# A change to a kernel

A Trainium2 kernel in raw Bass. Each change is traced through the code before it is run; then its result is given, and at the end why.

## The inputs

From the reference program:

~~~python
D_MODEL = 1024
BATCH = 1
SEQ = 512
DEPTH = 1
N_Q_HEADS = 16
N_KV_HEADS = 4
HEAD_DIM = 64
WINDOW = 128
ATTN_BLOCK = 128
ATTN_Q = N_Q_HEADS * HEAD_DIM
ATTN_KV = N_KV_HEADS * HEAD_DIM
SSM_EXPAND = 2
D_INNER = SSM_EXPAND * D_MODEL
SSM_HEAD_DIM = 64
N_SSM_HEADS = D_INNER // SSM_HEAD_DIM
N_SSM_GROUPS = 4
HEADS_PER_GROUP = N_SSM_HEADS // N_SSM_GROUPS
D_STATE = 128
CONV_WIDTH = 4
CHUNK = 128
CONV_DIM = D_INNER + 2 * N_SSM_GROUPS * D_STATE
OFF_Q = 0
OFF_K = OFF_Q + ATTN_Q
OFF_V = OFF_K + ATTN_KV
OFF_Z = OFF_V + ATTN_KV
OFF_XBC = OFF_Z + D_INNER
OFF_DT = OFF_XBC + CONV_DIM
OFF_GA = OFF_DT + N_SSM_HEADS
OFF_GS = OFF_GA + D_MODEL
D_IN_PROJ = OFF_GS + D_MODEL
D_FF = 2816
FFN_RES_WEIGHT = 0.5
LN_EPS = 1e-5
RMS_EPS = 1e-5
DEEPNORM_ALPHA = (2.0 * DEPTH) ** 0.25
DEEPNORM_BETA = (8.0 * DEPTH) ** -0.25
_first_inputs = first_inputs
_narrow_inputs = first_inputs
SB_HEADS = 8
SB_HEAD_DIM = 64
SB_WIDTH = SB_HEADS * SB_HEAD_DIM
SB_BLOCK = 128
def setup_inputs(seed=0):
    out = dict(first_inputs(seed))
    for name, value in second_inputs(seed + 1).items():
        if name != "x":
            out[name + "_2"] = value
    for name, value in third_inputs(seed + 2).items():
        if name != "x":
            out[name + "_3"] = value
    return out
def setup_inputs(seed=0):
    import zlib
    import numpy as np
    out = dict(_drawn_inputs(seed))
    spreads = {}
    factors = {'mix_post_g_2': 2.881, 'norm2_g_3': 3.502}
    for name, (base, spread) in spreads.items():
        noise = np.random.default_rng([zlib.crc32(name.encode()), seed]).standard_normal(out[name].shape)
        drawn = base * np.exp(spread * noise) if base else spread * noise
        out[name] = jnp.asarray(drawn.astype(out[name].dtype))
    for name, factor in factors.items():
        out[name] = (out[name] * factor).astype(out[name].dtype)
    return out
~~~

## The kernel

This version passes the check below. Parts that the changes do not touch are left out, as marked.

~~~python
import numpy as np
import concourse.bass as bass
import concourse.mybir as mybir
from contextlib import ExitStack
F32 = mybir.dt.float32
F32R = mybir.dt.float32r
ALU = mybir.AluOpType
ACT = mybir.ActivationFunctionType
AX = mybir.AxisListType
MUL, ADD, SUB, MAX, MIN = ALU.mult, ALU.add, ALU.subtract, ALU.max, ALU.min
SLOT = 1024
NSLOT = 4
# ... lines 13 to 26 left out
    at, n = {}, 0
# ... lines 28 to 62 left out
def const_layout():
    out, sizes = {}, []
    for g, c in enumerate(constants()):
# ... lines 66 to 78 left out
class Flag:
    def __init__(self, b, name, owner):
        self.b, self.name, self.owner, self.n = b, name, owner, 0
        self.kept = None
# ... lines 83 to 87 left out
    def up(self, *key):
        self.n += 1
        self.b.newest[self.owner] = (self, self.n)
        if key:
            assert (self.name, key) not in self.b.counts, (self.name, key)
            self.b.counts[self.name, key] = self.n
        return self.sem, 1
    def at(self, *key):
        known = self.b.known
        return self.sem, 1 if known is None else known[self.name, key]
    def now(self):
        return self.sem, self.n
class Group:
    def __init__(self, b, name):
        self.pe = Flag(b, f"{name}_banks", "pe")
        self.act = Flag(b, f"{name}_scalar", "act")
        self.dve = Flag(b, f"{name}_vector", "dve")
        self.pool = Flag(b, f"{name}_pool", "pool")
        for f in (self.pe, self.act, self.dve, self.pool):
            b.flags[f.name] = f
class Bank:
    def __init__(self, ap, emptied):
        self.ap, self.emptied = ap, emptied
class Area:
    def __init__(self, b, at):
        self.b, self.at = b, at
    def take(self, name, *shape, dtype=F32):
        n = 1
        for s in shape:
            n *= s
        assert self.at + n <= FLOATS, (name, self.at + n)
        self.b.n_tensors += 1
        t = self.b.nc.alloc_sbuf_tensor_at(f"{name}_{self.b.n_tensors}", [128, n], dtype,
                                           offset=ORIGIN + 4 * self.at, align_bytes=4)
        self.at += n
        a = t[:, :]
        if len(shape) == 2:
            return a.rearrange("p (a b) -> p a b", a=shape[0])
        if len(shape) == 3:
            return a.rearrange("p (a b c) -> p a b c", a=shape[0], b=shape[1])
        if len(shape) == 4:
            return a.rearrange("p (a b c d) -> p a b c d", a=shape[0], b=shape[1], c=shape[2])
        return a
# ... lines 131 to 135 left out
def in_turns(programs):
    programs = list(programs)
    while programs:
        programs = [g for g in programs if next(g, "end") != "end"]
class Chunk:
    def __init__(self, name, rows, cols, free):
        self.name, self.rows, self.cols, self.free = name, rows, cols, free
        self.K, self.n = len(rows), sum(c[1] for c in cols)
        assert self.K * self.n <= SLOT, (name, self.K, self.n)
def down_rows(n, first=0):
    return [[(k * 128, 128)] for k in range(first, first + n)]
class Halves:
    def __init__(self, high, low):
        self.high, self.low = high, low
    def cut(self, s):
        return Halves(lambda k: self.high(k)[:, s], lambda k: self.low(k)[:, s])
class Builder:
    def __init__(self, nc, ctx, io, out, known):
        self.nc, self.ctx, self.io = nc, ctx, io
        self.out = out.rearrange("(t p) f -> p t f", p=128)
        self.known, self.counts, self.newest, self.flags = known, {}, {}, {}
        self.n_tensors = 0
        self.banks = [ctx.enter_context(nc.psum_tensor(f"bank{i}", [128, 512], F32))[:, :]
                      for i in range(8)]
        self.bank_n, self.emptied, self.bk, self.held = 0, [()] * 8, {}, {}
        self.chunks, self.ids, self.places, self.plan, self.woff = [], {}, {}, [], 0
        self.ring_sem = [ctx.enter_context(nc.semaphore(f"s_ring{i}")) for i in range(NSLOT)]
        self.loads = {}
        self.out_sem = ctx.enter_context(nc.semaphore("s_out"))
        a = self.base = Area(self, 0)
        self.slots = [a.take("ring", SLOT) for _ in range(NSLOT)]
        self.cl, self.csize = const_layout()
        self.cx = {0: a.take("const", self.csize[0])}
        self.colat, self.ncol = col_at()
        self.colt = a.take("cols", self.ncol)
        self.X = a.take("X", 4, 1024)
        self.XH = a.take("x_high", 8, 512, dtype=F32R)
        self.XL = a.take("x_low", 8, 512, dtype=F32R)
        self.UH = [a.take("w_high", SLOT, dtype=F32R) for _ in range(NU)]
        self.UL = [a.take("w_low", SLOT, dtype=F32R) for _ in range(NU)]
        self.units, self.unit_of, self.n_high, self.n_low = [], {}, 0, 0
        self.small = a.take("small", 256)
        self.MOD, self.GN, self.cond = a.take("MOD", 48), a.take("GN", 2, 8), a.take("cond", 8)
        self.ident = self.const("ident")
        self.split = Group(self, "split")
        self.x = Halves(lambda k: self.XH[:, k, :], lambda k: self.XL[:, k, :])
    def chunk(self, key, name, rows, cols, free):
        self.ids[key] = len(self.chunks)
        self.chunks.append(Chunk(name, rows, cols, free))
    def place(self, ch):
        k = str((ch.name, ch.rows, ch.cols))
        if k not in self.places:
            self.places[k] = self.woff
            self.plan.append((ch.name, ch.rows, ch.cols))
            self.woff += 128 * ch.K * ch.n
        return self.places[k]
    def unit(self, key, name, rows, cols, used):
        i = self.unit_of[key] = len(self.units)
        self.units.append((key, used))
        self.chunk(key, name, rows, cols, lambda: self.split.dve.at("low", i))
    def halves(self, key):
        i, ch = self.unit_of[key] % NU, self.chunks[self.ids[key]]
        return [u[i][:, 0:ch.K * ch.n].rearrange("p (k n) -> p k n", k=ch.K) for u in (self.UH, self.UL)]
    def slot(self, key):
        c = self.ids[key]
        return self.slots[c % NSLOT][:, 0:self.chunks[c].K * self.chunks[c].n]
    def w(self, key):
        c = self.ids[key]
        ch = self.chunks[c]
        return self.slots[c % NSLOT][:, 0:ch.K * ch.n].rearrange("p (k n) -> p k n", k=ch.K)
# ... lines 206 to 216 left out
    def bank(self, key, *emptied, hold=False):
        while self.bank_n % 8 in self.held.values():
            self.bank_n += 1
        i = self.bank_n % 8
        self.bank_n += 1
        if hold:
            self.held[key] = i
        b = Bank(self.banks[i], self.emptied[i])
        self.emptied[i] = emptied
        assert key not in self.bk, key
        self.bk[key] = b.ap
        return b
    def drop(self, key):
        del self.held[key]
# ... lines 231 to 236 left out
        at = [self.known["sealed", stage, o] for o in ("pe", "act", "dve", "pool")]
# ... lines 238 to 259 left out
    at = sum(b.csize[:g])
    b.nc.gpsimd.dma_start(b.cx[g], b.io["consts"][:, at:at + b.csize[g]]).then_inc(b.load_sem(f"const{g}"), 16)
def sync_weights(b):
    sp = b.nc.sync
    for c, ch in enumerate(b.chunks):
        if c >= NSLOT:
            sp.wait_ge(*b.chunks[c - NSLOT].free())
        at, n = b.place(ch), 128 * ch.K * ch.n
        src = b.io["W"][at:at + n].rearrange("(p n) -> p n", p=128)
        sp.dma_start(b.slots[c % NSLOT][:, 0:ch.K * ch.n], src).then_inc(b.ring_sem[c % NSLOT], 16)
def scalar_ahead(b, key):
    ac = b.nc.scalar
    while b.n_high <= min(b.unit_of[key] + AHEAD, len(b.units) - 1):
        i = b.n_high
        u = b.units[i][0]
        src = b.slot(u)
        ac.wait_ge(*b.loaded(u))
        if i >= NU:
            ac.wait_ge(*b.units[i - NU][1]())
        ac.activation(b.UH[i % NU][:, 0:src.shape[1]], src, ACT.Copy).then_inc(*b.split.act.up("high", i))
        b.n_high += 1
def vector_ahead(b, key):
    dv = b.nc.vector
    while b.n_low <= min(b.unit_of[key] + AHEAD, len(b.units) - 1):
        i = b.n_low
        src = b.slot(b.units[i][0])
        n = src.shape[1]
        dv.wait_ge(*b.split.act.at("high", i))
        dv.tensor_tensor(b.UL[i % NU][:, 0:n], src, b.UH[i % NU][:, 0:n].bitcast(F32),
                         SUB).then_inc(*b.split.dve.up("low", i))
# ... lines 290 to 311 stand in the diff
        for r in ready(t):
            pe.wait_ge(*r)
    for key, bank in zip(keys, banks):
        if half == 0:
            for e in bank.emptied:
                pe.wait_ge(*e)
        tensor_tile(b, g, key, [key], 0, b.x.cut(s), bank.ap[:, s], signal=half == 1)
def rows_units(b, g, tag, name, cols):
    n = sum(c[1] for c in cols)
    per = min(SLOT // n, 8)
    for q, k in enumerate(range(0, 8, per)):
# ... lines 323 to 325 left out
def tensor_rows(b, g, tag, x, bank_of):
    pe, k, banks = b.nc.tensor, 0, []
    while k < 8:
        u = (tag, "w", k)
        tensor_await(b, u)
        wh, wl = b.halves(u)
        n, per = wh.shape[2], wh.shape[1]
        for q in range(per):
            for t in range(4):
# ... lines 335 to 339 left out
                out, xh, xl = banks[t].ap[:, 0:n], x.high(k + q)[:, s], x.low(k + q)[:, s]
                pe.matmul(out, xh, wl[:, q, :], start=k + q == 0, stop=False)
                pe.matmul(out, xl, wh[:, q, :], start=False, stop=False)
                i = pe.matmul(out, xh, wh[:, q, :], start=False, stop=k + q == 7)
# ... lines 344 to 348 left out
class Down:
    def __init__(self, b, area, tag, nk, src, units=4):
        self.tag, self.nk, self.src, self.n = tag, nk, src, units
        self.H = [area.take(f"{tag}_in", 2, 256, dtype=F32R) for _ in range(units)]
    def used(self, g, i):
        p, k = i // self.nk, i % self.nk
        return g.pe.at(self.tag, "row", 2 * p + 1, 1) if k == self.nk - 1 else g.pe.at(self.tag, "part", i)
# ... lines 356 to 358 left out
def scalar_down_part(b, g, d, i, ready):
# ... lines 360 to 366 left out
    ac.activation(d.H[i % d.n][:, 0, :], d.src(k)[:, 256 * p:256 * p + 256], ACT.Copy).then_inc(*g.act.up("in_high", d.tag, i))
# ... lines 368 to 381 left out
def vector_down(b, g, d, p):
    for k in range(d.nk):
# ... lines 384 to 386 left out
        vector_ahead(b, (d.tag, i))
        yield k
def tensor_down(b, g, d, p, emptied):
    pe = b.nc.tensor
    banks = {(t, h): b.bank((d.tag, t, h), emptied(t, h)) for t in (2 * p, 2 * p + 1) for h in range(2)}
    for k in range(d.nk):
        i = p * d.nk + k
        u = d.H[i % d.n]
        wh, wl = b.halves((d.tag, i))
        pe.wait_ge(*g.dve.at("in_low", d.tag, i))
        tensor_await(b, (d.tag, i))
        for t in (2 * p, 2 * p + 1):
            s = slice(128 * (t % 2), 128 * (t % 2) + 128)
            for h in range(2):
# ... lines 401 to 404 left out
                pe.matmul(out, u[:, 0, s], wl[:, 0, c], start=k == 0, stop=False)
                pe.matmul(out, u[:, 1, s], wh[:, 0, c], start=False, stop=False)
                x = pe.matmul(out, u[:, 0, s], wh[:, 0, c], start=False, stop=k == d.nk - 1)
                if k == d.nk - 1:
                    x.then_inc(*g.pe.up(d.tag, "row", t, h))
        if k < d.nk - 1:
            x.then_inc(*g.pe.up(d.tag, "part", i))
        yield k
def tensor_turn_rows(b, g, tag, t, src, nk, emptied):
    pe = b.nc.tensor
    for k0 in range(0, nk, 4):
        bank = b.bank(("turn", tag, t, k0), *emptied(t, k0))
        for e in bank.emptied:
            pe.wait_ge(*e)
        for k in range(k0, k0 + 4):
            x = pe.transpose(bank.ap[:, (k - k0) * 128:(k - k0 + 1) * 128], src(k), b.ident)
        x.then_inc(*g.pe.up("turn", tag, t, k0))
def four(ap):
    return ap.rearrange("p (k c) -> p k c", k=4)
def scalar_turned(b, g, tag, t, high, nk=4):
    ac, s = b.nc.scalar, slice(t * 128, t * 128 + 128)
    for k0 in range(0, nk, 4):
        ac.wait_ge(*g.pe.at("turn", tag, t, k0))
        ac.activation(high[:, k0:k0 + 4, s], four(b.bk["turn", tag, t, k0]), ACT.Copy).then_inc(*g.act.up("turned", tag, t, k0))
def vector_turned(b, g, tag, t, high, low, nk=4):
    dv, s = b.nc.vector, slice(t * 128, t * 128 + 128)
    for k0 in range(0, nk, 4):
        dv.wait_ge(*g.act.at("turned", tag, t, k0))
        dv.tensor_tensor(low[:, k0:k0 + 4, s], four(b.bk["turn", tag, t, k0]), high[:, k0:k0 + 4, s].bitcast(F32),
                         SUB).then_inc(*g.dve.up("turned", tag, t, k0))
def vector_root_of(b, f, out, var, eps, scale, key):
    b.nc.vector.tensor_scalar(out, var, scale, eps, MUL, ADD).then_inc(*f.up(*key))
class Ada:
    def __init__(self, b):
        self.g = Group(b, "ada")
# ... lines 440 to 464 left out
    bank = b.bank(("ada", i), a.g.dve.at("mod", i))
# ... lines 466 to 497 left out
def vector_norm_apply(b, g, t, G, rows):
# ... lines 499 to 505 left out
    for e in rows:
# ... lines 507 to 515 left out
def gpsimd_norm_shift(b, g, t, G, rows):
    x = b.X[:, t, :]
    for e in rows:
# ... lines 519 to 523 left out
class XTurn:
    def __init__(self, g, tag):
        self.g, self.tag = g, tag
def tensor_x_turn(b, s, t):
    b.nc.tensor.wait_ge(*normed(s.g, t))
    tensor_turn_rows(b, s.g, s.tag, t, lambda k: b.X[:, t, k * 128:(k + 1) * 128], 8,
                     lambda t, k0: [s.g.dve.at("turned", s.tag, t, k0)])
# ... lines 531 to 536 left out
class Ffn:
    def __init__(self, b, ada, tag, pre, norm, ada_from):
        self.tag, self.pre, self.norm, self.ada, self.ada_from = tag, pre, norm, ada, ada_from
        self.g = Group(b, tag)
        a = Area(b, b.base.at)
        self.hid = a.take(f"{tag}_hid", 22, 512)
        self.gate = [a.take(f"{tag}_gate", 512) for _ in range(3)]
        self.acc = [a.take(f"{tag}_ada", 512) for _ in range(2)]
        self.G = a.take(f"{tag}_norm", 2, 1024)
        self.down = Down(b, a, f"{tag}d", 22, lambda k: self.hid[:, k, :])
        self.end = a.at
        self.order = [(what, j) for i in range(11) for what in range(2) for j in (2 * i, 2 * i + 1)]
        self.turn = XTurn(self.g, f"{tag}x")
def ffn_units(b, s):
    for m, (what, j) in enumerate(s.order):
# ... lines 552 to 566 left out
        bank = b.bank((tag, m), ffn_emptied(s, m))
# ... lines 568 to 575 left out
def scalar_ffn(b, s):
    ac, g = b.nc.scalar, s.g
    for m, (what, j) in enumerate(s.order):
        scalar_ahead(b, (s.tag, m))
        if what == 0:
# ... lines 581 to 583 left out
            ac.activation(s.gate[j % 3], b.bk[s.tag, m], ACT.Silu).then_inc(*g.act.up("silu", j))
def hid_ready(s):
    return lambda k: [s.g.dve.at("hid", k)]
def vector_ffn(b, s):
    dv, g = b.nc.vector, s.g
    for m, (what, j) in enumerate(s.order):
        vector_ahead(b, (s.tag, m))
        if what == 1:
            dv.wait_ge(*g.pe.at(s.tag, m))
            dv.wait_ge(*g.act.at("silu", j))
            dv.tensor_tensor(s.hid[:, j, :], b.bk[s.tag, m], s.gate[j % 3], MUL).then_inc(*g.dve.up("hid", j))
# ... lines 595 to 605 left out
def gpsimd_ffn(b, s, ready):
    gp, g = b.nc.gpsimd, s.g
    for i, what in enumerate("gb"):
# ... lines 609 to 612 left out
            gp.wait_ge(*r)
        gp.tensor_scalar(b.X[:, t, :], b.X[:, t, :], ALPHA, None, MUL).then_inc(*g.pool.up("alpha", t))
    for t in range(3):
        gpsimd_norm_shift(b, g, t, s.G, ffn_rows(b, s))
# ... lines 617 to 624 stand in the diff
        nk = len(self.rows)
        if nk == 4:
            return [(self.tag, "y", m - m % 2)], m % 2
        return [(self.tag, "y", m, k) for k in range(0, nk, 8)], 0
GATES = 4
def gate_units(b, s, m0, then=None):
    for m in range(m0, min(m0 + GATES, 8)):
        b.unit((s.tag, "g", m), s.wname, down_rows(8), [(s.goff + 128 * m, 128)], lambda m=m: s.g.pe.at(s.tag, "g", m))
        if then and m == m0 + AHEAD - 1:
# ... lines 634 to 641 stand in the diff
        for k in range(0, nk, 8) if nk > 4 else ():
            b.unit((s.tag, "y", m, k), s.bname, s.rows[k:k + 8], [(128 * m, 128)],
                   (lambda m=m: s.g.pe.at(s.tag, "y", m)) if k + 8 == nk else (lambda m=m: s.g.pe.at("part", s.tag, "y", m)))
def tensor_gates(b, s, m0, m1):
    pe = b.nc.tensor
    for m in range(m0, m1):
        bank = b.bank((s.tag, "g", m), s.g.act.at("sigmoid", s.tag, m))
        for e in bank.emptied:
            pe.wait_ge(*e)
        tensor_tile(b, s.g, (s.tag, "g", m), [(s.tag, "g", m)], 0, b.x, bank.ap)
# ... lines 652 to 658 stand in the diff
        bank = b.bank((s.tag, "y", m), s.g.dve.at("gated", s.tag, m))
        for e in bank.emptied:
            pe.wait_ge(*e)
        units, j = s.y_units(m)
        tensor_tile(b, s.g, (s.tag, "y", m), units, j, s.y, bank.ap)
def scalar_gates(b, s, m0, m1):
    ac, n = b.nc.scalar, len(s.gs)
    for m in range(m0, m1):
        scalar_ahead(b, (s.tag, "g", m))
        ac.wait_ge(*s.g.pe.at(s.tag, "g", m))
# ... lines 669 to 677 stand in the diff
def vector_gates(b, s, m0, m1):
    for m in range(m0, m1):
        vector_ahead(b, (s.tag, "g", m))
# ... lines 681 to 687 stand in the diff
        dv.wait_ge(*s.g.pe.at(s.tag, "y", m))
        dv.wait_ge(*s.g.act.at("sigmoid", s.tag, m))
        if s.ms and m >= len(s.ms):
            dv.wait_ge(*s.g.pool.at("merged", s.tag, m - len(s.ms)))
        out = s.ms[m % len(s.ms)] if s.ms else s.merged[:, m, :]
        dv.tensor_tensor(out, b.bk[s.tag, "y", m], s.gs[m % len(s.gs)], MUL).then_inc(*s.g.dve.up("gated", s.tag, m))
def gpsimd_branch(b, s):
    gp = b.nc.gpsimd
    for m in range(8):
        gp.wait_ge(*s.g.dve.at("gated", s.tag, m))
        gp.tensor_tensor(s.merged[:, m, :], s.merged[:, m, :], s.ms[m % len(s.ms)], ADD).then_inc(
            *s.g.pool.up("merged", s.tag, m))
def merged_ready(s):
    return lambda k: [s.g.pool.at("merged", s.tag, k)]
# ... lines 702 to 729 left out
class Mix1:
    def __init__(self, b):
        a = Area(b, b.base.at)
        self.merged = a.take("m1_merged", 8, 512)
        self.dtb, self.al, self.dsk = (a.take(f"m1_{n}", 32) for n in ("dt_bias", "a_log", "d_skip"))
        at = a.at
# ... lines 736 to 742 left out
        self.S = [a.take("a1_s", 2, 256) for _ in range(5)]
        self.PT = [a.take("a1_pt", 4, 128) for _ in range(3)]
        self.sm = [a.take("a1_sm", 16) for _ in range(5)]
        self.YH = a.take("a1_yh", 8, 512, dtype=F32R)
        self.YL = a.take("a1_yl", 8, 512, dtype=F32R)
# ... lines 748 to 754 stand in the diff
        self.XS = a.take("m1_xs", 4, 2048)
        after_xs = a.at
        self.BT = a.take("m1_bt", 4, 512)
# ... lines 758 to 762 left out
        at = a.at
# ... lines 764 to 783 left out
        self.bs = Branch(self.gb, "bs1", "w_in", OGS, "w_ssm_branch", down_rows(16),
                         Halves(lambda k: self.YXH[:, :, k * 128:(k + 1) * 128], lambda k: self.YXL[:, :, k * 128:(k + 1) * 128]),
                         self.merged, [a.take("bs1_gate", 512) for _ in range(4)],
# ... lines 787 to 789 left out
        self.down = Down(b, a, "o1", 8, lambda k: self.merged[:, k, :], 3)
        self.turn = XTurn(self.gw, "x2")
def mix1_units(b, s):
    for m, (lo, hi) in enumerate(PAIRS1):
# ... lines 794 to 797 left out
    branch_units(b, s.ba)
# ... lines 799 to 803 left out
    gate_units(b, s.bs, 0)
# ... lines 805 to 813 left out
        bank = b.bank(("q1", m), g.act.at("q", m))
# ... lines 815 to 818 left out
        bank = b.bank(("k1", m), g.dve.at("k", m))
# ... lines 820 to 827 left out
def vector_rows_ahead(b, tag):
    for k in range(8):
        if (tag, "w", k) in b.unit_of:
            vector_ahead(b, (tag, "w", k))
def scalar_qkv1(b, s):
    ac, g = b.nc.scalar, s.gq
    for m in range(8):
        scalar_ahead(b, ("q1", m))
        ac.wait_ge(*g.pe.at("q1", m))
        ac.activation(s.QT[:, m, :], b.bk["q1", m], ACT.Copy, scale=0.125).then_inc(*g.act.up("q", m))
# ... lines 838 to 840 left out
def vector_qkv1(b, s):
# ... lines 842 to 845 left out
    for m in range(8):
        vector_ahead(b, ("q1", m))
    for m in range(2):
        vector_ahead(b, ("k1", m))
# ... lines 850 to 863 left out
        gp.dma_start(dst, b.io[n].partition_broadcast(128)).then_inc(b.load_sem(n), 16)
    gp.memset(s.KP, 0.0).then_inc(*g.pool.up("k_zero"))
    gp.memset(s.VP[:, :, :, 64:128], 0.0).then_inc(*g.pool.up("v_zero"))
def tensor_att1(b, s):
# ... lines 868 to 874 stand in the diff
            bank = b.bank(("ao1", i), g.dve.at("out", i))
            for e in bank.emptied:
                pe.wait_ge(*e)
            pe.wait_ge(*g.act.at("turned", i))
            q0 = 0 if n else 1
            parts = [(h, q) for h in range(2) for q in range(q0, 2)]
            for h, q in parts:
# ... lines 882 to 887 stand in the diff
            bank = b.bank(("t1", i), g.act.at("turned", i))
            for e in bank.emptied:
                pe.wait_ge(*e)
            pe.wait_ge(*g.dve.at("probs", i))
            for h in range(2):
                for q in range(0 if n else 1, 2):
                    x = pe.transpose(bank.ap[:, (2 * h + q) * 128:(2 * h + q + 1) * 128],
                                     s.S[i % 5][:, h, q * 128:(q + 1) * 128], b.ident)
# ... lines 896 to 908 left out
def vector_att1(b, s):
    dv, g, f = b.nc.vector, s.ga, s.ga.dve
    band = b.const("band")
    dv.wait_ge(*b.arrived("const1"))
# ... lines 913 to 918 stand in the diff
            dv.wait_ge(*g.pe.at("out", i))
            dv.tensor_copy(s.YH[:, j, n * 128:(n + 1) * 128], b.bk["ao1", i][:, 0:128]).then_inc(*f.up("high", i))
            dv.wait_ge(*f.at("high", i))
            dv.tensor_tensor(s.YL[:, j, n * 128:(n + 1) * 128], b.bk["ao1", i][:, 0:128],
                             s.YH[:, j, n * 128:(n + 1) * 128].bitcast(F32), SUB).then_inc(*f.up("out", i))
        p, i = r - 2, r - 1
        if 0 <= p < N:
            c0 = 0 if s.units[p][0] else 128
            nmp, esp, sup, rcp = (s.sm[p % 5][:, 2 * q:2 * q + 2] for q in range(4))
            xp = s.S[p % 5][:, :, c0:256]
            dv.wait_ge(*g.act.at("exp", p))
            dv.tensor_tensor(rcp, sup, esp, ADD).then_inc(*f.up("total", p))
        if 0 <= i < N:
# ... lines 932 to 935 left out
            x = s.S[i % 5][:, :, c0:256]
# ... lines 937 to 950 left out
            dv.tensor_tensor(xp, xp, bc(rcp, 2, 256 - c0p(s, p)), MUL).then_inc(*f.up("probs", p))
        if 0 <= i < N:
            dv.wait_ge(*f.at("max", i))
            dv.tensor_tensor(nm, nm, sink, MIN).then_inc(*f.up("shift", i))
            dv.wait_ge(*f.at("shift", i))
            dv.tensor_tensor(es, nm, sink, SUB).then_inc(*f.up("sink", i))
def c0p(s, i):
    return 0 if s.units[i][0] else 128
def scalar_att1(b, s):
# ... lines 960 to 965 stand in the diff
            ac.wait_ge(*g.pe.at("turned", i))
            if i >= 3:
                ac.wait_ge(*g.pe.at("out", i - 3))
            ac.activation(s.PT[i % 3].rearrange("p (h q) c -> p h q c", h=2)[:, :, q0:2, :],
                          b.bk["t1", i].rearrange("p (h q c) -> p h q c", h=2, q=2)[:, :, q0:2, :],
                          ACT.Copy).then_inc(*f.up("turned", i))
        i = r - 1
        if 0 <= i < N:
            c0 = c0p(s, i)
            nm, es, su, rc = (s.sm[i % 5][:, 2 * q:2 * q + 2] for q in range(4))
            x = s.S[i % 5][:, :, c0:256]
            ac.wait_ge(*g.dve.at("shift", i))
            for h in range(2):
                ac.activation(x[:, h, :], x[:, h, :], ACT.Exp, bias=nm[:, h:h + 1],
                              accum_out=su[:, h:h + 1]).then_inc(*f.up())
            ac.wait_ge(*g.dve.at("sink", i))
            ac.activation(es, es, ACT.Exp).then_inc(*f.up("exp", i))
def tensor_conv1(b, s):
    pe, g = b.nc.tensor, s.gcv
    def turn(m):
        if not 0 <= m < 20:
            return
        src = s.BT[:, m - 16, :] if m >= 16 else s.cs[m % 3]
        bank = b.bank(("xt1", m), g.dve.at("turned", m))
# ... lines 990 to 996 left out
        bank = b.bank(("x1", m), g.act.at("copied", m))
# ... lines 998 to 1004 left out
def scalar_conv1(b, s):
    ac, g, f = b.nc.scalar, s.gcv, s.gcv.act
    for m in range(24):
# ... lines 1008 to 1011 left out
        ac.activation(s.cb[m % 3][:, 3:515], b.bk["x1", m], ACT.Copy).then_inc(*f.up("copied", m))
# ... lines 1013 to 1018 left out
def vector_conv1(b, s):
# ... lines 1020 to 1027 left out
    for m in range(24):
        vector_ahead(b, ("x1", m))
# ... lines 1030 to 1049 left out
def tensor_ssd1(b, s):
    pe, g = b.nc.tensor, s.gd
    incl, units, N = b.const("incl"), s.ssd, 16
    bank = b.bank("e3", g.act.at("e3"))
# ... lines 1054 to 1056 left out
    for c in range(4):
        for q, mat in enumerate(("incl", "after", "ones")):
# ... lines 1059 to 1125 left out
    units, N = s.ssd, 16
# ... lines 1127 to 1176 left out
def gpsimd_ssd1(b, s):
# ... lines 1178 to 1181 left out
    for i, (c, q) in enumerate(s.ssd):
        if i >= 2:
            gp.wait_ge(*g.pe.at("seg", i - 2, 1))
        gp.tensor_tensor(s.LH[i % 2], bc(b.const("after"), 1, 8), bc(s.DA[:, c, q * 8:q * 8 + 8], 2, 128),
                         MUL).then_inc(*f.up("lh", i))
# ... lines 1187 to 1198 left out
        bank = b.bank(("zt", kk), g.dve.at("turned", kk))
# ... lines 1200 to 1216 left out
def scalar_z1_turn(b, s, q):
    ac, g = b.nc.scalar, s.gz
    for kk in range(4 * q, 4 * q + 4):
        ac.wait_ge(*g.pe.at("turned", kk))
        ac.activation(s.YXH[:, :, kk * 128:(kk + 1) * 128], four(b.bk["zt", kk]), ACT.Copy,
# ... lines 1222 to 1291 left out
def gpsimd_z1(b, s):
    gp = b.nc.gpsimd
    for i, what in enumerate("gb"):
# ... lines 1295 to 1301 left out
class Turn:
    def __init__(self, b, area, g, tag, gain, shift=None):
        self.g, self.tag, self.gain, self.shift = g, tag, gain, shift
        self.xn = area.take(f"{tag}_xn", 4, 1024)
        self.tmp = area.take(f"{tag}_turned", 8, 128) if shift else None
# ... lines 1307 to 1325 left out
def tensor_xn_turn(b, s, t):
    b.nc.tensor.wait_ge(*s.g.dve.at("rms", s.tag, t))
    tensor_turn_rows(b, s.g, s.tag, t, lambda k: s.xn[:, t, k * 128:(k + 1) * 128], 8,
                     lambda t, k0: [s.g.dve.at("turned", s.tag, t, k0)])
def scalar_xn_turn(b, s, t):
    ac, g, c = b.nc.scalar, s.g, slice(t * 128, t * 128 + 128)
    for k in range(8):
        k0 = k - k % 4
        if k == k0:
            ac.wait_ge(*g.pe.at("turn", s.tag, t, k0))
        src = b.bk["turn", s.tag, t, k0][:, (k - k0) * 128:(k - k0 + 1) * 128]
        if s.shift:
            x = ac.activation(b.XH[:, k, c], src, ACT.Identity, scale=s.gain(k), bias=s.shift(k))
        else:
            x = ac.activation(b.XH[:, k, c], src, ACT.Copy, scale=s.gain(k))
        x.then_inc(*(g.act.up("turned", s.tag, t, k0) if k % 4 == 3 else g.act.up()))
def vector_xn_turn(b, s, t):
    dv, g, c = b.nc.vector, s.g, slice(t * 128, t * 128 + 128)
    for k in range(8):
        k0 = k - k % 4
        if k == k0:
            dv.wait_ge(*g.act.at("turned", s.tag, t, k0))
        src, high = b.bk["turn", s.tag, t, k0][:, (k - k0) * 128:(k - k0 + 1) * 128], b.XH[:, k, c].bitcast(F32)
        if s.shift:
            dv.tensor_scalar(s.tmp[:, k, :], src, s.gain(k), s.shift(k), MUL, ADD).then_inc(*g.dve.up())
        else:
            x = dv.scalar_tensor_tensor(b.XL[:, k, c], src, s.gain(k), high, MUL, SUB)
            x.then_inc(*(g.dve.up("turned", s.tag, t, k0) if k % 4 == 3 else g.dve.up()))
        if s.shift and k % 4 == 3:
            dv.wait_ge(*g.dve.now())
            dv.tensor_tensor(b.XL[:, k0:k0 + 4, c], s.tmp[:, k0:k0 + 4, :], b.XH[:, k0:k0 + 4, c].bitcast(F32),
                             SUB).then_inc(*g.dve.up("turned", s.tag, t, k0))
def scalar_post_square(b, g, tag, t, Y, sq):
    ac = b.nc.scalar
    for h in range(2):
        ac.wait_ge(*g.pe.at(tag, "row", t, h))
        ac.activation(Y[:, t, h * 512:(h + 1) * 512], b.bk[tag, t, h], ACT.Copy).then_inc(*g.act.up("kept", t, h))
# ... lines 1363 to 1386 left out
class Mix2:
    def __init__(self, b):
        a = Area(b, b.base.at)
        b.cx[2] = a.take("const2", b.csize[2])
        self.merged = a.take("m2_merged", 8, 512)
        m0 = a.at
        halves = lambda h, l: Halves(lambda k: h[:, k, :], lambda k: l[:, k, :])
        self.gq, self.gs, self.gb = Group(b, "qkv2"), Group(b, "stick"), Group(b, "gated2")
# ... lines 1395 to 1397 left out
        gates = Area(b, a.at)
# ... lines 1399 to 1404 left out
        self.ba = Branch(self.gb, "ba2", "w_in_2", 4112, "p_a_2", rows4, halves(self.YAH, self.YAL), self.merged,
                         [gates.take("ba2_gate", 512) for _ in range(5)], (), False)
# ... lines 1407 to 1422 left out
        self.S = a.take("l2_state", 2, 256)
# ... lines 1424 to 1429 left out
        self.Q, self.K = a.take("l2_q", 2, 512), a.take("l2_k", 2, 512)
# ... lines 1431 to 1438 left out
        self.units = [(t, q) for t in range(4) for q in range(2)]
# ... lines 1440 to 1446 left out
class FirstNorm:
    def __init__(self, b, area):
        self.g = Group(b, "norm2")
        self.turn = Turn(b, area, self.g, "n2", lambda k: b.col("mix_pre_g_2", k))
# ... lines 1451 to 1477 left out
        bank = b.bank(("q2", m), q2_emptied(s, m))
# ... lines 1479 to 1482 left out
def scalar_qkv2(b, s):
    ac, g = b.nc.scalar, s.gq
    for m in range(8):
        scalar_ahead(b, ("q2", m))
        if m < 4:
            ac.wait_ge(*g.pe.at("q2", m))
            ac.activation(s.QT[:, m, :], b.bk["q2", m], ACT.Copy, scale=0.125).then_inc(*g.act.up("q", m))
# ... lines 1490 to 1583 left out
def vector_stick(b, s):
# ... lines 1585 to 1587 left out
    for r in range(8 + 3):
        h = r - 3
        if 0 <= h < 8 and h % 2:
            j = h // 2
            dv.wait_ge(*g.pe.at("out", h))
            dv.tensor_copy(s.YAH[:, j, :], b.bk["so", j]).then_inc(*f.up("high", j))
            dv.wait_ge(*f.at("high", j))
# ... lines 1595 to 1624 left out
        bank = b.bank(("sp", t), g.dve.at("spread", t))
# ... lines 1626 to 1698 left out
def tensor_gla_in(b, s):
    pe, g = b.nc.tensor, s.gl
    for m in range(4):
        bank = b.bank(("lqk", m), g.act.at("q", m) if m < 2 else g.dve.at("k", m))
# ... lines 1703 to 1705 left out
    bank = b.bank("lgd", g.dve.at("gd"))
# ... lines 1707 to 1711 left out
    for q in range(2):
        bank = b.bank(("lg", q), g.dve.at("gate", q))
        for e in bank.emptied:
            pe.wait_ge(*e)
        pe.matmul(bank.ap, s.gup[0:16, q * 128:(q + 1) * 128], s.gd[0:16, :], start=True,
                  stop=True).then_inc(*g.pe.up("gate", q))
# ... lines 1718 to 1728 left out
def scalar_gla_in(b, s):
    ac, g, f = b.nc.scalar, s.gl, s.gl.act
    for m in range(2):
        scalar_ahead(b, ("lqk", m))
        ac.wait_ge(*g.pe.at("lqk", m))
        ac.activation(s.Q[:, m, :], b.bk["lqk", m], ACT.Copy, scale=0.125).then_inc(*f.up("q", m))
# ... lines 1735 to 1737 left out
    for t in range(4):
        ac.wait_ge(*g.pe.at("lv", t))
        ac.activation(s.LV[:, t, :], b.bk["lv", t], ACT.Copy).then_inc(*f.up("v", t))
# ... lines 1741 to 1744 left out
    ac.wait_ge(*g.dve.at("gate", 1))
# ... lines 1746 to 1756 left out
def vector_gla_in(b, s):
    dv, g, f = b.nc.vector, s.gl, s.gl.dve
    for m in range(4):
        vector_ahead(b, ("lqk", m))
        if m >= 2:
            dv.wait_ge(*g.pe.at("lqk", m))
            dv.tensor_copy(s.K[:, m - 2, :], b.bk["lqk", m]).then_inc(*f.up("k", m))
# ... lines 1764 to 1767 left out
    for q in range(2):
        dv.wait_ge(*g.pe.at("gate", q))
        dv.tensor_scalar(s.R[:, q, :], b.bk["lg", q], b.col("gla_b_gate_2", q), -1.0, ADD,
                         MUL).then_inc(*f.up("gate", q))
# ... lines 1772 to 1791 left out
    for q in range(2):
        dv.tensor_tensor(s.KI[0:64, q, 0, :], s.K[0:64, q, :], s.T[0:64, q, :], MUL).then_inc(*f.up())
        dv.tensor_tensor(s.KI[64:128, q, 1, :], s.K[64:128, q, :], s.T[64:128, q, :], MUL).then_inc(*f.up())
# ... lines 1795 to 1805 left out
def gpsimd_gla_in(b, s):
# ... lines 1807 to 1812 left out
    gp.memset(s.S, 0.0).then_inc(*f.up("zero"))
# ... lines 1814 to 1855 left out
def scalar_gla(b, s):
    ac, g, f = b.nc.scalar, s.gm, s.gm.act
    for r in range(9):
        i = r - 1
        if 0 <= i < 8:
            t, q = s.units[i]
            ac.wait_ge(*g.pe.at("o", i))
            ac.activation(s.O[:, t, 256 * q:256 * q + 256], b.bk["lo", i][:, 0:256], ACT.Copy).then_inc(*f.up("o", i))
        i = r
        if i < 8:
# ... lines 1866 to 1868 left out
            ac.activation(s.AT[i % 3], b.bk["la", i][:, 0:256].rearrange("p (h c) -> p h c", h=2),
                          ACT.Copy).then_inc(*f.up("attn", i))
# ... lines 1871 to 1931 left out
class Ffn2:
    def __init__(self, b):
        a = Area(b, b.base.at)
        self.g, self.gd = Group(b, "ffn2u"), Group(b, "ffn2d")
        self.hid = a.take("c2_hid", 22, 512)
        self.down = Down(b, a, "c2d", 22, lambda k: self.hid[:, k, :])
        at = a.at
        self.cb = [a.take("c2_in", 514) for _ in range(3)]
        self.cy = [a.take("c2_y", 512) for _ in range(3)]
        self.ga = [a.take("c2_gelu", 512) for _ in range(3)]
        self.order = [(what, j) for i in range(11) for what in range(2) for j in (2 * i, 2 * i + 1)]
        a = Area(b, at)
        self.Y = a.take("c2_out", 4, 1024)
        self.G = a.take("c2_norm", 1024)
        self.sq = a.take("c2_sq", 1024)
        self.turn = Turn(b, a, self.gd, "n3", lambda k: b.GN[:, 0, k:k + 1], lambda k: b.MOD[:, k:k + 1])
# ... lines 1948 to 1958 left out
        bank = b.bank(("c2u", m), g.act.at("copied", m))
# ... lines 1960 to 1962 left out
def scalar_ffn2(b, s):
    ac, g = b.nc.scalar, s.g
    for m, (what, j) in enumerate(s.order):
# ... lines 1966 to 1969 left out
        ac.activation(s.cb[m % 3][:, 2:514], b.bk["c2u", m], ACT.Copy).then_inc(*g.act.up("copied", m))
# ... lines 1971 to 2000 left out
class Mix3:
    def __init__(self, b):
        a = Area(b, b.base.at)
        self.GT2 = a.take("m3_gate2", 1024)
        keep = a.at
        b.cx[3] = a.take("const3", b.csize[3])
        self.GT = a.take("m3_gate", 1024)
        self.merged = a.take("m3_merged", 8, 512)
# ... lines 2009 to 2026 left out
        self.S = [a.take("a3_s", 512) for _ in range(5)]
        self.PT = [a.take("a3_pt", 512) for _ in range(3)]
        self.sm = [a.take("a3_sm", 8) for _ in range(5)]
        self.units = [(n, j, h, br) for n in range(4) for j in range(4)
                      for h, br in ((0, 1), (0, 2), (1, 1), (1, 2), (0, 0))]
# ... lines 2032 to 2062 left out
        self.gs = a.take("d3_gs", 32)[0:4]
# ... lines 2064 to 2124 left out
        bank = b.bank(("q3", m), q3_emptied(s, m))
# ... lines 2126 to 2131 left out
        bank = b.bank(("phi1", i), g.act.at("hidden", i))
# ... lines 2133 to 2141 left out
        bank, w = b.bank(("phi2", i), g.dve.at("compressed", i)), b.w(("phi2", i))
# ... lines 2143 to 2153 left out
def scalar_qkv3(b, s):
    ac, g = b.nc.scalar, s.gq
    for m in range(8):
        scalar_ahead(b, ("q3", m))
        if m < 4:
            ac.wait_ge(*g.pe.at("q3", m))
            ac.activation(s.QT[:, m, :], b.bk["q3", m], ACT.Copy, scale=0.125).then_inc(*g.act.up("q", m))
    scalar_rows_ahead(b, "v3")
    for t in range(4):
        ac.wait_ge(*g.dve.at("v", t))
        ac.activation(s.GA[:, t, :], b.bk["v3", t][:, 256:280], ACT.Sigmoid).then_inc(*g.act.up("gates", t))
# ... lines 2165 to 2272 left out
def vector_nsa(b, s):
# ... lines 2274 to 2277 left out
    for r in range(N + 5):
        i = r - 5
        if 0 <= i < N and s.units[i][3] == 0:
# ... lines 2281 to 2283 left out
            dv.tensor_copy(s.YAH[:, j, c], o).then_inc(*f.up("high", i // 5))
            dv.wait_ge(*f.at("high", i // 5))
# ... lines 2286 to 2307 left out
        if 0 <= p < N:
            np_, jp, hp, brp = s.units[p]
            xp = s.S[p % 5]
            gate = lambda h: s.GA[:, np_, 3 * (jp + 4 * h) + brp:3 * (jp + 4 * h) + brp + 1]
            dv.wait_ge(*f.at("share", p))
            if brp:
                x_ = xp[:, 0:(np_ + 1) * 128]
                dv.tensor_scalar(x_, x_, kp[:, 4:5], gate(hp), MUL, MUL).then_inc(*f.up("probs", p))
            else:
                for h in range(2):
                    x_ = xp[:, 31 * h:31 * h + 31]
                    dv.tensor_scalar(x_, x_, kp[:, 4 + h:5 + h], gate(h), MUL, MUL).then_inc(*f.up())
# ... lines 2320 to 2329 left out
def scalar_nsa(b, s):
    ac, g, f, N = b.nc.scalar, s.ga, s.ga.act, len(s.units)
    for r in range(N + 4):
        i = r - 3
        if 0 <= i < N:
# ... lines 2335 to 2339 left out
            ac.activation(s.PT[i % 3][0:m, 0:w], b.bk["nt", i][0:m, 0:w], ACT.Copy).then_inc(*f.up("turned", i))
# ... lines 2341 to 2365 left out
        bank = b.bank(("pout", q), g.dve.at("out", q))
# ... lines 2367 to 2372 left out
        bank = b.bank(("pin", q), g.act.at("pin", q))
# ... lines 2374 to 2378 left out
def scalar_pools(b, s):
    ac, g = b.nc.scalar, s.gp
    for q in range(4):
# ... lines 2382 to 2386 left out
        ac.activation(s.pa[q % 2][:, 16:528], b.bk["pin", q], ACT.Copy).then_inc(*g.act.up("pin", q))
    scalar_branch(b, s.bp)
def vector_pools(b, s):
# ... lines 2390 to 2397 left out
    for q in range(4):
# ... lines 2399 to 2414 left out
        dv.tensor_scalar(s.YBH[:, q, :], b.bk["pout", q], b.col("pool_scale_3", q), None, MUL).then_inc(*f.up("high", q))
        dv.wait_ge(*f.at("high", q))
# ... lines 2417 to 2430 left out
        bank = b.bank(("xt3", m), g.dve.at("turned", m))
# ... lines 2432 to 2438 left out
        bank = b.bank(("x3", m), g.act.at("copied", m))
# ... lines 2440 to 2444 left out
def scalar_conv3(b, s):
    ac, g, f = b.nc.scalar, s.gcv, s.gcv.act
    for m in range(12):
# ... lines 2448 to 2451 left out
        ac.activation(s.cb[m % 3][:, 3:515], b.bk["x3", m], ACT.Copy).then_inc(*f.up("copied", m))
# ... lines 2453 to 2485 left out
def tensor_decay3(b, s):
    pe, g = b.nc.tensor, s.gg
    bank = b.bank("gd3", g.dve.at("rows"))
# ... lines 2489 to 2493 left out
    x.then_inc(*g.pe.up("rows"))
    bank = b.bank("eg3", g.dve.at("columns"))
# ... lines 2496 to 2502 left out
        bank = b.bank(("gb3", h), g.dve.at("spread", h))
# ... lines 2504 to 2507 left out
def scalar_decay3(b, s):
    ac, g, f = b.nc.scalar, s.gg, s.gg.act
    ac.activation(s.BE, s.BA[:, :, 0:4], ACT.Sigmoid).then_inc(*f.up("beta"))
# ... lines 2511 to 2523 left out
def vector_decay3(b, s):
# ... lines 2525 to 2531 left out
    dv.wait_ge(*g.pe.at("rows"))
    dv.tensor_copy(s.gr, b.bk["gd3"][0:4, :]).then_inc(*f.up("rows"))
# ... lines 2534 to 2538 left out
    dv.tensor_tensor_scan(s.gs, b.const("m4")[0:4], s.gr[:, 0:32], 0.0, MUL, ADD).then_inc(*f.up())
# ... lines 2540 to 2580 left out
        bank = b.bank((name, c, w), emptied)
# ... lines 2582 to 2587 left out
        bank = b.bank((*name, c, w), emptied)
# ... lines 2589 to 2644 left out
def scalar_delta(b, s, c, w):
    ac, g, f = b.nc.scalar, s.gd, s.gd.act
    def out(dst, name):
        ac.wait_ge(*g.pe.at(*name, c, w))
        ac.activation(pair(dst, w), b.bk[(*name, c, w)][:, 0:256].rearrange("p (h c) -> p h c", h=2),
                      ACT.Copy).then_inc(*f.up(*name, c, w))
# ... lines 2651 to 2665 left out
    for i in range(2):
# ... lines 2667 to 2669 left out
        ac.activation(s.OI[r, 2 * w:2 * w + 2, :],
                      b.bk["qs", i, c, w][r, 0:256].rearrange("p (h c) -> p h c", h=2),
                      ACT.Copy).then_inc(*f.up("o", i, c, w))
# ... lines 2673 to 2834 left out
def vector_gated_sum(b, g, tag, t, GT, tmp):
    dv = b.nc.vector
    for h in range(2):
# ... lines 2838 to 2840 left out
        dv.tensor_tensor(tmp[h], b.bk[tag, t, h], GT[:, h * 512:(h + 1) * 512], MUL).then_inc(*g.dve.up("part", t, h))
def gpsimd_gated_sum(b, g, t, tmp):
    for h in range(2):
        x = b.X[:, t, h * 512:(h + 1) * 512]
        b.nc.gpsimd.wait_ge(*g.dve.at("part", t, h))
# ... lines 2846 to 2855 left out
        bank = b.bank(("f3u", m), g.act.at("relu", m))
# ... lines 2857 to 2905 left out
class Steps:
    def __init__(self, first, gap, turn):
        self.first, self.gap, self.turn = first, gap, turn
    def at(self, k, n):
        return [t for t in range(2) if self.first + t * self.gap + n == k]
# ... lines 2911 to 2918 left out
    at = STEPS[d.nk]
# ... lines 2920 to 2925 left out
    at = STEPS[d.nk]
# ... lines 2927 to 2963 left out
    at = STEPS[d.nk]
# ... lines 2965 to 2979 left out
    at = STEPS[d.nk]
# ... lines 2981 to 2995 left out
    at = STEPS[d.nk]
# ... lines 2997 to 3027 left out
    at = STEPS[d.nk]
# ... lines 3029 to 3056 left out
    at = STEPS[d.nk]
# ... lines 3058 to 3075 left out
    at = STEPS[d.nk]
# ... lines 3077 to 3105 left out
    at = STEPS[32]
# ... lines 3107 to 3113 left out
    at = STEPS[32]
# ... lines 3115 to 3127 left out
class Stages:
    def __init__(self, b):
        self.ada = Ada(b)
        self.gx = Group(b, "input")
        self.f1 = Ffn(b, self.ada, "f1", "ffn1", "ln1", 0)
        self.staged = self.f1.hid[:, 14:22, :]
        self.m1 = Mix1(b)
        self.f2 = Ffn(b, self.ada, "f2", "ffn2", "ln3", 11)
        self.n2 = FirstNorm(b, Area(b, self.f2.end))
        self.m2 = Mix2(b)
        self.c2 = Ffn2(b)
        self.m3 = Mix3(b)
        ffn_units(b, self.f1)
        mix1_units(b, self.m1)
        ffn_units(b, self.f2)
        mix2_units(b, self.m2)
        ffn2_units(b, self.c2)
        mix3_units(b, self.m3)
def scalar_input(b, p, h):
    s = slice(256 * h, 256 * h + 256)
    b.nc.scalar.wait_ge(*b.arrived(f"xT{h}"))
    b.nc.scalar.activation(b.XH[:, :, s], p.staged[:, :, s], ACT.Copy).then_inc(*p.gx.act.up("high", h))
def vector_input(b, p, h):
    s = slice(256 * h, 256 * h + 256)
    b.nc.vector.wait_ge(*p.gx.act.at("high", h))
    b.nc.vector.tensor_tensor(b.XL[:, :, s], p.staged[:, :, s], b.XH[:, :, s].bitcast(F32),
                              SUB).then_inc(*p.gx.dve.up("low", h))
# ... lines 3155 to 3540 left out
def lay_out(inputs, plan, blocks, arrays):
    W = np.empty(sum(STREAM[b] for b in blocks), np.float32)
    at = 0
    for name, rows, cols in plan:
# ... lines 3545 to 3552 left out
        K = len(rows)
# ... lines 3554 to 3590 left out
def launch(inputs, blocks, run, make):
# ... lines 3592 to 3594 left out
    for name, a in arrays.items():
        io[name] = nc.dram_tensor(f"in_{name}", a.shape, F32, kind="ExternalInput").ap()
    total = sum(STREAM[b] for b in blocks)
    io["W"] = nc.dram_tensor("in_W", (total,), F32, kind="ExternalInput").ap()
# ... lines 3599 to 3611 left out
~~~

## The check

Each version is built for the chip and then run in the instruction-level simulator with its race detector on. The run must end, and the outputs must be finite and agree with the reference within bounds. A version can fail by a data race, a semaphore race, a deadlock, NaN or inf, wrong values, a read of memory that it has not written, or a refusal by the build. The simulator fills memory that was never written with NaN and refuses most reads of bytes that still belong to an earlier tile. The race detector takes semaphore waits and drains, with what follows from them, as order. Queue order serves between TensorE's matmuls and transposes, except in the row-tile case below; on another engine it does not order a compute instruction's write after an earlier compute instruction's read, whatever the distance. It also counts as data races, when nothing orders them, two engines on one PSUM bank and 32-partition quadrant, reads included; two matmuls from different row tiles of one tiling mode into one bank and quadrant; and two Pool instructions in which different Q7 cores both read or both write the same 16 partitions, the cores being counted from each operand's start partition. A wait on an engine's compute instruction covers its earlier compute instructions. Most reads of SBUF or PSUM bytes last written under another tensor's name are refused, padding included.

## Change 1, to the kernel above

~~~diff
--- before.py
+++ after.py
@@ -290,22 +290,29 @@
         b.n_low += 1
 def tensor_await(b, unit):
     b.nc.tensor.wait_ge(*b.split.dve.at("low", b.unit_of[unit]))
-def tensor_tile(b, g, key, units, j, x, out, signal=True):
-    pe, k0 = b.nc.tensor, 0
+def tile_steps(b, g, key, units, j, x, out, signal=True, step=24):
+    pe, k0, n_done = b.nc.tensor, 0, 0
     for n, u in enumerate(units):
         tensor_await(b, u)
         wh, wl = b.halves(u)
         K, c = wh.shape[1], slice(j * 128, min(j * 128 + 128, wh.shape[2]))
-        for k in range(K):
-            pe.matmul(out, wh[:, k, c], x.low(k0 + k), start=n == 0 and k == 0, stop=False)
-            pe.matmul(out, wl[:, k, c], x.high(k0 + k), start=False, stop=False)
-        for k in range(K):
-            i = pe.matmul(out, wh[:, k, c], x.high(k0 + k), start=False, stop=n == len(units) - 1 and k == K - 1)
+        last = n == len(units) - 1
+        for q in range(3 * K):
+            k = q // 2 if q < 2 * K else q - 2 * K
+            w = wl if q < 2 * K and q % 2 else wh
+            v = x.low(k0 + k) if q < 2 * K and q % 2 == 0 else x.high(k0 + k)
+            i = pe.matmul(out, w[:, k, c], v, start=n == 0 and q == 0, stop=last and q == 3 * K - 1)
+            n_done += 1
+            if q == 3 * K - 1 and not last:
+                i.then_inc(*g.pe.up("part", *key))
+            if q == 3 * K - 1 and last and signal:
+                i.then_inc(*g.pe.up(*key))
+            if n_done % step == 0:
+                yield
         k0 += K
-        if n < len(units) - 1:
-            i.then_inc(*g.pe.up("part", *key))
-    if signal:
-        i.then_inc(*g.pe.up(*key))
+def tensor_tile(b, g, key, units, j, x, out, signal=True):
+    for _ in tile_steps(b, g, key, units, j, x, out, signal):
+        pass
 def tensor_first(b, g, keys, banks, half, ready):
     pe, s = b.nc.tensor, slice(256 * half, 256 * half + 256)
     for t in (2 * half, 2 * half + 1):
@@ -617,8 +624,8 @@
 def ffn_rows(b, s):
     return [b.arrived(f"{s.norm}{what}") for what in "gb"]
 class Branch:
-    def __init__(self, g, tag, wname, goff, bname, rows, y, merged, gates, parts, early):
-        self.g, self.tag, self.rows, self.y, self.merged = g, tag, rows, y, merged
+    def __init__(self, g, tag, wname, goff, bname, rows, y, merged, gates, parts, early, woven=False):
+        self.g, self.tag, self.rows, self.y, self.merged, self.woven = g, tag, rows, y, merged, woven
         self.wname, self.goff, self.bname, self.early = wname, goff, bname, early
         self.gs, self.ms = gates, parts
     def y_units(self, m):
@@ -634,8 +641,11 @@
             then()
 def branch_units(b, s, then=None):
     nk = len(s.rows)
+    if s.woven:
+        gate_units(b, s, 0, then)
+        gate_units(b, s, GATES)
     for m in range(8):
-        if m % GATES == 0 and (m or not s.early):
+        if m % GATES == 0 and (m or not s.early) and not s.woven:
             gate_units(b, s, m, then if m == 0 else None)
         if nk == 4 and m % 2 == 0:
             b.unit((s.tag, "y", m), s.bname, s.rows, [(128 * m, 256)], lambda m=m: s.g.pe.at(s.tag, "y", m + 1))
@@ -652,7 +662,7 @@
 def tensor_branch(b, s, after):
     pe = b.nc.tensor
     for m in range(8):
-        if m % GATES == 0 and (m or not s.early):
+        if m % GATES == 0 and (m or not s.early) and not s.woven:
             tensor_gates(b, s, m, m + GATES)
         for e in after if m == 0 else ():
             pe.wait_ge(*e)
@@ -669,9 +679,32 @@
         if m >= n:
             ac.wait_ge(*s.g.dve.at("gated", s.tag, m - n))
         ac.activation(s.gs[m % n], b.bk[s.tag, "g", m], ACT.Sigmoid).then_inc(*s.g.act.up("sigmoid", s.tag, m))
+def woven_gates(b, s, step, keep):
+    for m in range(9):
+        if m < 8:
+            bank = b.bank((s.tag, "g", m), s.g.act.at("gate", s.tag, m), hold=True)
+            for e in bank.emptied:
+                b.nc.tensor.wait_ge(*e)
+            steps = tile_steps(b, s.g, (s.tag, "g", m), [(s.tag, "g", m)], 0, b.x, bank.ap, step=step)
+        for n, _ in enumerate(steps if m < 8 else range(keep)):
+            if m and n == keep - 1:
+                b.drop((s.tag, "g", m - 1))
+            yield
+def scalar_woven_gate(b, s, m):
+    if m:
+        b.nc.scalar.wait_ge(*s.g.pe.at(s.tag, "g", m - 1))
+        b.nc.scalar.activation(s.gs[m - 1], b.bk[s.tag, "g", m - 1], ACT.Copy).then_inc(*s.g.act.up("gate", s.tag, m - 1))
+    if m < 8:
+        scalar_ahead(b, (s.tag, "g", m))
+def scalar_woven_sigmoids(b, s):
+    for m in range(8):
+        b.nc.scalar.wait_ge(*s.g.act.at("gate", s.tag, m))
+        b.nc.scalar.activation(s.gs[m], s.gs[m], ACT.Sigmoid).then_inc(*s.g.act.up("sigmoid", s.tag, m))
 def scalar_branch(b, s):
+    if s.woven:
+        scalar_woven_sigmoids(b, s)
     for m in range(8):
-        if m % GATES == 0 and (m or not s.early):
+        if m % GATES == 0 and (m or not s.early) and not s.woven:
             scalar_gates(b, s, m, m + GATES)
         for u in s.y_units(m)[0]:
             scalar_ahead(b, u)
@@ -681,7 +714,7 @@
 def vector_branch(b, s):
     dv = b.nc.vector
     for m in range(8):
-        if m % GATES == 0 and (m or not s.early):
+        if m % GATES == 0 and (m or not s.early) and not s.woven:
             vector_gates(b, s, m, m + GATES)
         for u in s.y_units(m)[0]:
             vector_ahead(b, u)
@@ -748,7 +781,7 @@
         self.units = [(n, j) for n in range(4) for j in range(8)]
         self.ba = Branch(self.gb, "ba1", "w_in", OGA, "w_attn_branch", [[(64 * lo, 64), (64 * hi, 64)] for lo, hi in PAIRS1],
                          Halves(lambda k: self.YH[:, k, :], lambda k: self.YL[:, k, :]), self.merged,
-                         [x.rearrange("p h k -> p (h k)") for x in self.S], (), False)
+                         [a.take("ba1_gate", 512) for _ in range(8)], (), False, True)
         a = Area(b, at)
         self.gcv, self.gd = Group(b, "conv1"), Group(b, "ssd1")
         xs_at = a.at
@@ -868,7 +901,9 @@
     pe, g = b.nc.tensor, s.ga
     pe.wait_ge(*s.gq.act.at("q", 7))
     pe.wait_ge(*s.gq.dve.at("v", 3))
+    gates = woven_gates(b, s.ba, 3, 3)
     for r in range(len(s.units) + 5):
+        next(gates, None)
         i = r - 4
         if 0 <= i < len(s.units):
             n, j = s.units[i]
@@ -882,6 +917,7 @@
                 x = pe.matmul(bank.ap[:, 0:128], s.VP[:, n - 1 + q, j // 4, 64 * h:64 * h + 128],
                               s.PT[i % 3][:, 2 * h + q, :], start=(h, q) == parts[0], stop=(h, q) == parts[-1])
             x.then_inc(*g.pe.up("out", i))
+        next(gates, None)
         i = r - 3
         if 0 <= i < len(s.units):
             n, j = s.units[i]
@@ -913,6 +949,8 @@
     dv.wait_ge(*s.gq.dve.at("sinks"))
     N = len(s.units)
     for r in range(N + 5):
+        if r % 4 == 0 and r < 32:
+            vector_ahead(b, (s.ba.tag, "g", r // 4))
         i = r - 5
         if 0 <= i < N:
             n, j = s.units[i]
@@ -960,6 +998,8 @@
     ac, g, f = b.nc.scalar, s.ga, s.ga.act
     N = len(s.units)
     for r in range(N + 4):
+        if r % 4 == 0 and r < 36:
+            scalar_woven_gate(b, s.ba, r // 4)
         i = r - 3
         if 0 <= i < N:
             q0 = 0 if s.units[i][0] else 1
~~~

### Trace

1. Hunks in order.
 - `tensor_tile` becomes a drain over the generator `tile_steps`. It touches matmul order, start/stop, and the "part" and final increments on `g.pe`.
 - `Branch` gains `woven`. `branch_units` then puts gate units 0..7 ahead of all y units.
 - `tensor_branch`, `scalar_branch` and `vector_branch` skip their gate calls when woven. `scalar_branch` first calls `scalar_woven_sigmoids`.
 - New functions: `woven_gates` (held banks, flag `act "gate"`), `scalar_woven_gate`, `scalar_woven_sigmoids`.
 - `Mix1.ba` gets eight new `ba1_gate` tiles of 512 floats instead of views of the five `S` tiles.
 - `tensor_att1` makes two `next(gates, None)` calls per round. `vector_att1` calls `vector_ahead` every fourth round below 32. `scalar_att1` calls `scalar_woven_gate` every fourth round below 36.

2. Is `tile_steps` the same arithmetic? Take K=8, q=0..23. q=0 gives k=0, `w=wh`, `v=x.low(k0)`, start true. q=1 gives `wl` with `x.high(k0)`. q=15 gives k=7, `wl`, high. q=16 gives k=0, `wh`, high. q=23 gives k=7, stop true on the last unit. That is the removed order exactly. For n>0, q=0 has start false. "part" increments ride q=3K-1 of non-last units, and the final increment rides the last one if `signal`. `k0 += K` is kept. The plain wrapper exhausts the generator, so where its yields fall is immaterial.

3. Does the woven generator finish? Gate units have K=8 and n=128 (1024 = SLOT), so 24 matmuls at step 3 give 8 yields. Eight tiles give 64 yields, and the m=8 pass over `range(3)` gives 3, total 67. `tensor_att1` has 32+5=37 rounds, hence 74 calls. The 68th call ends the generator and the rest return None. The increment for tile m is attached before its eighth yield, so it is emitted on the second call of round 4m+3. Tile 7 ends in round 31.

4. Held banks. `hold=True` at tile m takes a bank at the first call of round 4m. `b.drop` for m-1 occurs at n=2 of tile m, call 8m+2, which is the first call of round 4m+1. Tile 7 is dropped at call 66, round 33. At most two banks are held, and each `drop` deletes an existing key once. The `while self.bank_n % 8 in self.held.values()` loop keeps score, turn and out tiles away from them. A gate's start therefore cannot clear another open group's bits, since `first_mm` works per bank.

5. Who reads a gate bank, and is its reuse ordered? Scalar waits `g.pe.at(tag,"g",m-1)`, copies the bank into `gs[m-1]`, and increments `"gate"`. The bank was recorded with `s.g.act.at("gate", s.tag, m)` as emptied, and the next user waits on that. The last copy, m=8 at r=32, is inside `range(36)`. The flag name matches on both sides, and for the woven branch "sigmoid" is now raised only in `scalar_woven_sigmoids`. PE and ACT accesses to the bank are ordered by semaphores in both directions.

6. Deadlock, first trips. Scalar r=0 calls `scalar_ahead` for gate 0, and vector r=0 calls `vector_ahead`. Tensor round 0 awaits `low` of gate 0. Scalar's step needs only a loaded chunk and units older than the gates. Chunk release is `split.dve low`, in the same unit order that `branch_units` now lays out: g0..g7, then y.

7. Middle trip, m=4, round 16. Scalar waits for gate 3, emitted in tensor round 15. Tensor round 15 needs `turned(11)` from scalar round 14 and `probs(12)` from vector round 14. Both precede. Vector round 16 may wait for `high` from scalar round 16, which needs scalar round 15: `pe turned(12)` (tensor 15) and `shift(14)` (vector 15). No cycle arises. Tensor round 16 awaits `low` of gate 4, issued by vector round 16 or earlier.

8. Could `scalar_ahead` wait on a unit of the future? It waits for `units[i - NU]` with i up to gate m + AHEAD. With NU above AHEAD that is at most gate m-1, already awaited just above. With NU equal to AHEAD it would be gate m, finished in tensor round 4m+3, which needs scalar round 4m+2: a hang. The values of NU and AHEAD are left out, so this remains a risk and not a finding.

9. Bank pressure. Around a gate allocation, eight positions minus the held one and the new gate leave six attention tiles, two rounds at three per round. Out tile i is written in tensor round i+4 and read by vector in i+5, so reuse comes no sooner than i+6. The turn tile is read by scalar in the same round. Scores are evidently read in round i+1 (deciding lines omitted). All readers come before the waiting tensor round. A vector round 4m that stops for scalar depends only on tensor 4m-1, so reuse at tensor 4m+1 still resolves.

10. Last trip. At r=28 scalar and vector run `ahead` for gate 7, which may also cover the first y units. At r=32 scalar copies gate 7 without an ahead call. Then come the sigmoids and `scalar_ahead` of the y units, while `vector_branch` runs the matching `vector_ahead`. `unit_of` order stays monotonic on both engines.

11. New buffer accesses. `gs[m]` is first written whole by the Copy under its own name `ba1_gate`. The Sigmoid in place follows `wait_ge(act.at("gate", m))`, covering the same-engine read after write. Vector waits `act.at("sigmoid", m)` and reads `s.gs[m % 8]`. The removed wait on `gated(m-n)` protected reuse of a gate tile; with eight tiles for eight gates nothing is reused. Removing the alias onto `S` also removes a hazard, since `S` is live during attention. `s.ms` is empty, so the output goes to `merged` as before.

12. Gate operands. `b.x` was already read by q/k/v projection matmuls on TensorE, and no printed line of the attention stage rewrites XH or XL. ACT reading PSUM fp32 into SBUF fp32 is legal. ACT computes `func(scale*in+bias)`, so Copy then Sigmoid equals the former single Sigmoid.

13. Space and overlap. Eight tiles add 4096 floats (16 KiB) after YL. Several sizes, FLOATS and NU are left out, so the total cannot be formed; `take` would assert. The conv area restarts at `at` and may overlap the new tiles. The branch's own reads of YH/YL already stretch to its end there, and cross-stage waits ("sealed") exist, though the lines are mostly omitted.

14. Weighing. No printed line gives a race, a wrong sum or an unwritten read. The open risks are the space assertion, NU against AHEAD, and stage sealing of the new bytes. The riskiest new access is PE reusing a released gate bank after ACT reads it, closed by `s.g.act.at("gate", s.tag, m)` as emptied together with the drop only at n=2. The forecast is a pass, with a build refusal for space as the likeliest alternative.

Verdict before the run: it passes the check (chance of passing: 80 in 100).

### Result

The version passed the check. It also gave the right result on a Trainium2 chip.

## Why change 1 passed

A near version deadlocked:

~~~text
DeadlockException: Deadlock detected!
simulate(): machine quiescent with 24 timeline(s) still parked — deadlock:
  core 0 I-19569: parked on SemWait { wait: SyncWait { sync_type: semaphore, id: 119, ant_name: Some("s_att1_banks"), wait_mode: sem_ge_imm, wait_value: Some(7), wait_reg: None }, receive_overhead_ns: 8 }
  core 0 I-25194: parked on SemWait { wait: SyncWait { sync_type: semaphore, id: 211, ant_name: Some("s_split_scalar"), wait_mode: sem_ge_imm, wait_value: Some(104), wait_reg: None }, receive_overhead_ns: 7 }
[cut]
~~~

From that version to this one:

~~~diff
--- before.py
+++ after.py
@@ -680,11 +680,15 @@
             ac.wait_ge(*s.g.dve.at("gated", s.tag, m - n))
         ac.activation(s.gs[m % n], b.bk[s.tag, "g", m], ACT.Sigmoid).then_inc(*s.g.act.up("sigmoid", s.tag, m))
-def woven_gates(b, s, step):
-    for m in range(8):
-        bank = b.bank((s.tag, "g", m), s.g.act.at("gate", s.tag, m), hold=True)
-        for e in bank.emptied:
-            b.nc.tensor.wait_ge(*e)
-        yield from tile_steps(b, s.g, (s.tag, "g", m), [(s.tag, "g", m)], 0, b.x, bank.ap, step=step)
-        b.drop((s.tag, "g", m))
+def woven_gates(b, s, step, keep):
+    for m in range(9):
+        if m < 8:
+            bank = b.bank((s.tag, "g", m), s.g.act.at("gate", s.tag, m), hold=True)
+            for e in bank.emptied:
+                b.nc.tensor.wait_ge(*e)
+            steps = tile_steps(b, s.g, (s.tag, "g", m), [(s.tag, "g", m)], 0, b.x, bank.ap, step=step)
+        for n, _ in enumerate(steps if m < 8 else range(keep)):
+            if m and n == keep - 1:
+                b.drop((s.tag, "g", m - 1))
+            yield
 def scalar_woven_gate(b, s, m):
     if m:
@@ -898,5 +902,5 @@
     pe.wait_ge(*s.gq.act.at("q", 7))
     pe.wait_ge(*s.gq.dve.at("v", 3))
-    gates = woven_gates(b, s.ba, 3)
+    gates = woven_gates(b, s.ba, 3, 3)
     for r in range(len(s.units) + 5):
         next(gates, None)
@@ -946,4 +950,6 @@
     N = len(s.units)
     for r in range(N + 5):
+        if r % 4 == 0 and r < 32:
+            vector_ahead(b, (s.ba.tag, "g", r // 4))
         i = r - 5
         if 0 <= i < N:
@@ -987,6 +993,4 @@
             dv.wait_ge(*f.at("shift", i))
             dv.tensor_tensor(es, nm, sink, SUB).then_inc(*f.up("sink", i))
-        if r % 4 == 0 and r < 32:
-            vector_ahead(b, (s.ba.tag, "g", r // 4))
 def c0p(s, i):
     return 0 if s.units[i][0] else 128
@@ -995,4 +999,6 @@
     N = len(s.units)
     for r in range(N + 4):
+        if r % 4 == 0 and r < 36:
+            scalar_woven_gate(b, s.ba, r // 4)
         i = r - 3
         if 0 <= i < N:
@@ -1015,6 +1021,4 @@
             ac.wait_ge(*g.dve.at("sink", i))
             ac.activation(es, es, ACT.Exp).then_inc(*f.up("exp", i))
-        if r % 4 == 0 and r < 36:
-            scalar_woven_gate(b, s.ba, r // 4)
 def tensor_conv1(b, s):
     pe, g = b.nc.tensor, s.gcv
~~~

The tight place is the bank of gate 0 when it returns to rotation. Counting one bank and one increment per score tile (those lines are left out), the near version takes gate 0, scores 0 to 2, turn 0, score 3, gate 1 and out 0: eight banks. The ninth, turn 1, lands on gate 0's bank, because `b.drop((s.tag, "g", m))` freed it in round 4. TensorE then waits for flag `"gate"` 0. Scalar raised that at the end of its round 4, after waiting for `"turned"` 1, which TensorE had not issued. On the same count `"turned"` 1 is increment 7 of `s_att1_banks`, matching the message. The `s_split_scalar` wait is likely Vector's, behind the stopped Scalar; TensorE's own wait is cut.

Here two lines keep it right. `if m and n == keep - 1` with keep 3 holds gate 0 until the first call of round 5, so turn 1 skips that bank. `scalar_woven_gate` also opens Scalar's round, so the copy needs only the gate matmuls finished in tensor round 3, ahead of the wait for `"turned"` 1. Each appears to break this cycle alone; neither was run alone. The rule comes from the code: an emptied wait must be met by an instruction that does not depend on what follows the wait on TensorE.

The trace in hindsight. The forecast was right. Steps 4 and 7 decided it: the drop falls in round 4m+1, and Scalar and Vector lean only on tensor rounds already issued. The trace never followed a released gate bank to its next taker, so the cycle through turn 1 is not named, though step 14 picks that bank as the riskiest access. Step 9 rests on left-out lines, with "evidently" for the score reads and three banks a round. The pass settles the doubts of steps 8 and 13: no hang from `NU` against `AHEAD`, no refusal for space, no fault over the `ba1_gate` bytes in this run.

To carry over. When matmuls are woven into a pipelined loop with rotating PSUM banks, count allocations to the next taker of each released bank, and check that the copy that empties it precedes, on its own queue, any wait for what TensorE issues after that taker's wait.
